# A change to a kernel

A Trainium2 kernel in Tile for eight cores. Each change is traced through the code before it is run; then its result is given, and at the end why.

## The inputs

From the reference program:

~~~python
D_MODEL = 1024
BATCH = 1
SEQ = 2048
DEPTH = 1
DN_HEADS = 4
DN_HEAD_DIM = 128
DN_WIDTH = DN_HEADS * DN_HEAD_DIM
DN_QKV_WIDTH = 3 * DN_WIDTH
DN_CONV = 4
DN_CHUNK = 64
SWA_HEADS = 8
SWA_KV_HEADS = 2
SWA_HEAD_DIM = 64
SWA_GROUP = SWA_HEADS // SWA_KV_HEADS
SWA_WIDTH = SWA_HEADS * SWA_HEAD_DIM
SWA_KV_WIDTH = SWA_KV_HEADS * SWA_HEAD_DIM
WINDOW = 128
SWA_BLOCK = 128
REL_BUCKETS = 32
REL_MAX_DIST = 128
N_BRANCHES = 2
D_FF = ((8 * D_MODEL // 3 + 255) // 256) * 256
D_IN = DN_QKV_WIDTH + DN_WIDTH + 2 * DN_HEADS + SWA_WIDTH + 2 * SWA_KV_WIDTH + N_BRANCHES * D_MODEL
EPS = 1e-6
kernel_name = "hybrid_gdn_swa_gated_merge"
_drawn_inputs = setup_float32
def setup_float32(seed: int = 0) -> dict:
    key = jax.random.key(0)
    ks = jax.random.split(key, 20)
    f32 = jnp.float32
    L = DEPTH
    def nrm(k, shape, scale):
        return jax.random.normal(k, shape, f32) * scale
    dt = jnp.exp(jax.random.uniform(ks[5], (L, DN_HEADS), f32, math.log(1e-3), math.log(1e-1)))
    return {
        "x": nrm(ks[0], (BATCH, SEQ, D_MODEL), 1.0),
        "attn_norm": 1.0 + nrm(ks[1], (L, D_MODEL), 0.02),
        "w_in": nrm(ks[2], (L, D_MODEL, D_IN), D_MODEL ** -0.5),
        "dn_conv": nrm(ks[3], (L, DN_CONV, DN_QKV_WIDTH), DN_CONV ** -0.5),
        "dn_a_log": jnp.log(jax.random.uniform(ks[4], (L, DN_HEADS), f32, 1.0, 16.0)),
        "dn_dt_bias": dt + jnp.log(-jnp.expm1(-dt)),
        "dn_out_norm": 1.0 + nrm(ks[6], (L, DN_HEAD_DIM), 0.02),
        "swa_q_norm": 1.0 + nrm(ks[7], (L, SWA_HEAD_DIM), 0.02),
        "swa_k_norm": 1.0 + nrm(ks[8], (L, SWA_HEAD_DIM), 0.02),
        "swa_sinks": nrm(ks[9], (L, SWA_HEADS), 0.5),
        "rel_bias": nrm(ks[10], (REL_BUCKETS, SWA_HEADS), 0.1),
        "w_branch_dn": nrm(ks[11], (L, DN_WIDTH, D_MODEL), DN_WIDTH ** -0.5),
        "w_branch_swa": nrm(ks[12], (L, SWA_WIDTH, D_MODEL), SWA_WIDTH ** -0.5),
        "w_out": nrm(ks[13], (L, D_MODEL, D_MODEL), D_MODEL ** -0.5),
        "ffn_norm": 1.0 + nrm(ks[14], (L, D_MODEL), 0.02),
        "w_gate": nrm(ks[15], (L, D_MODEL, D_FF), D_MODEL ** -0.5),
        "w_up": nrm(ks[16], (L, D_MODEL, D_FF), D_MODEL ** -0.5),
        "w_down": nrm(ks[17], (L, D_FF, D_MODEL), D_FF ** -0.5),
    }
def setup_float32(seed=0):
    import zlib
    import numpy as np
    out = dict(_drawn_inputs(seed))
    spreads = {}
    factors = {'attn_norm': 4.384,
     'dn_out_norm': 8.0,
     'swa_q_norm': 8.0,
     'swa_k_norm': 8.0,
     'swa_sinks': 200.0,
     'rel_bias': 24.277,
     'ffn_norm': 13.859}
    for name, (base, spread) in spreads.items():
        noise = np.random.default_rng([zlib.crc32(name.encode()), seed]).standard_normal(out[name].shape)
        drawn = base * np.exp(spread * noise) if base else spread * noise
        out[name] = __import__('jax').numpy.asarray(drawn.astype(out[name].dtype))
    for name, factor in factors.items():
        out[name] = (out[name] * factor).astype(out[name].dtype)
    return out
def setup_inputs():
    return {k: jnp.asarray(v).astype(jnp.bfloat16) for k, v in setup_float32(0).items()}
~~~

## The kernel

This version passes the check below. Parts that the changes do not touch are left out, as marked.

~~~python
import math
import numpy as np
import concourse.bass as bass
from concourse import mybir
F32 = mybir.dt.float32
BF = mybir.dt.bfloat16
I32 = mybir.dt.int32
AF = mybir.ActivationFunctionType
ALU = mybir.AluOpType
AX = mybir.AxisListType
NEG = -1.0e30
GROUPS = [list(range(8))]
NFT = 22
WB = 6
def input_shard_spec():
    return {}
def _bucket(dist):
    n = np.maximum(dist, 0)
    nf = np.maximum(n, 1).astype(np.float32)
    large = 16 + (np.log(nf / np.float32(16)) / np.float32(math.log(128 / 16)) * np.float32(16)).astype(np.int32)
    return np.where(n < 16, n, np.minimum(large, 31))
def _consts():
    i = np.arange(128)
    r, c = i[:, None], i[None, :]
    blk = lambda n: ((r // n) == (c // n)).astype(np.float32)
    ident = np.eye(128, dtype=np.float32)
    u_incl = (r <= c).astype(np.float32)
    m_incl = np.where(r <= c, 0.0, NEG).astype(np.float32)
    m_strict = np.where(r < c, 0.0, NEG).astype(np.float32)
    f32 = np.concatenate([ident, u_incl, m_incl, m_strict], axis=1)
    bm = np.concatenate([blk(16), blk(32) - blk(16), blk(64) - blk(32), blk(128) - blk(64), ident[::-1]], axis=1)
    one = np.zeros((32, 384), np.float32)
# ... lines 33 to 37 left out
    for k in range(8):
        per[k, k] = 1.0
        per[k, 8] = 1.0 if k > 0 else 0.0
        per[k, 9] = 0.0 if k > 0 else NEG
    return f32, bm, one, row, per
def kernel(tc, ins, outs):
    nc = tc.nc
    out = outs[0]
    V, A, P, T = nc.vector, nc.scalar, nc.gpsimd, nc.tensor
# ... lines 47 to 53 left out
    w_in = ins["w_in"]
    pid = nc.partition_id()
    from contextlib import ExitStack
    with ExitStack() as es:
        cst = es.enter_context(tc.sbuf_pool(name="cst", bufs=1))
        wp = es.enter_context(tc.sbuf_pool(name="wp", bufs=1))
        sb = es.enter_context(tc.sbuf_pool(name="sb", bufs=1))
        tmp = es.enter_context(tc.sbuf_pool(name="tmp", bufs=2))
        dram = es.enter_context(tc.tile_pool(name="dram", bufs=1, space=bass.MemoryType.DRAM))
# ... lines 63 to 65 left out
        def big(name, shape=None, dt=F32):
            return pbig.tile(shape or [128, 512], dt, name=name, tag="big")
        def dnp(name, shape=None, dt=F32):
            return pdn.tile(shape or [128, 512], dt, name=name, tag="dn")
        def attp(name, shape=None, dt=F32):
            return patt.tile(shape or [128, 512], dt, name=name, tag="att")
        xs = sb.tile([128, 3, 1024], BF, name="xs")
        start = (pid * 256 + 1920) % 2048
        nc.sync.dma_start(
            out=xs[:, 1:3, :], in_=x[0, bass.ds(pid * 256, 256), :].rearrange("(t p) d -> p t d", p=128)
        )
        nc.sync.dma_start(out=xs[:, 0, :], in_=x[0, bass.ds(start, 128), :])
        gB = cst.tile([128, 1024], BF, name="gB")
        P.dma_start(out=gB[:], in_=ins["attn_norm"][0:1, :].partition_broadcast(128))
        gB2 = cst.tile([128, 1024], BF, name="gB2")
        def wtile(src, c0, n, name):
            t = wp.tile([128, 8, n], BF, name=name, tag="w" if n > 8 else "wba", bufs=WB if n > 8 else 1)
            nc.sync.dma_start(out=t[:], in_=src[0, :, c0 : c0 + n].rearrange("(k p) c -> p k c", p=128))
            return t
        w_ba = wtile(w_in, 2048, 8, "w_ba")
        w_k = wtile(w_in, 512, 512, "w_k")
        w_v = wtile(w_in, 1024, 512, "w_v")
        w_q = wtile(w_in, 0, 512, "w_q")
        kf32 = cst.tile([128, 512], F32, name="kf32")
        P.dma_start(out=kf32[:], in_=t_f32[:, :])
# ... lines 91 to 94 left out
        per = cst.tile([128, 16], F32, name="per")
        P.dma_start(out=per[:], in_=t_per[bass.ds(pid, 1), :].partition_broadcast(128))
        ident = cst.tile([128, 128], BF, name="ident")
        V.tensor_copy(out=ident[:], in_=idf)
        small = cst.tile([64, 128], BF, name="small")
# ... lines 100 to 102 left out
        P.dma_start(out=small[48:49, :], in_=ins["dn_out_norm"][0:1, :])
# ... lines 104 to 106 left out
        hd = cst.tile([128, 16], BF, name="hd")
        P.dma_start(out=hd[:, 0:4], in_=ins["dn_a_log"][0:1, :].partition_broadcast(128))
        P.dma_start(out=hd[:, 4:8], in_=ins["dn_dt_bias"][0:1, :].partition_broadcast(128))
        P.dma_start(out=hd[:, 8:16], in_=ins["swa_sinks"][0:1, :].partition_broadcast(128))
        bm = cst.tile([128, 5, 128], BF, name="bm")
        P.dma_start(out=bm[:], in_=t_bm[:, :].rearrange("p (m c) -> p m c", m=5))
        P.dma_start(out=gB2[:], in_=ins["ffn_norm"][0:1, :].partition_broadcast(128))
        pst = dnp("pst", [128, 64], BF)
        T.transpose(pst[:, 0:51], small[0:51, :], ident[0:51, 0:51])
        colv = cst.tile([128, 64], F32, name="colv")
        V.tensor_copy(out=colv[:, 0:51], in_=pst[:, 0:51])
        hdf = cst.tile([128, 16], F32, name="hdf")
        V.tensor_copy(out=hdf[:], in_=hd[:])
        kg = cst.tile([128, 1], F32, name="kg")
        V.tensor_scalar(out=kg[:], in0=colv[:, 49:50], scalar1=colv[:, 50:51], scalar2=0.125, op0=ALU.mult, op1=ALU.mult)
        eps = cst.tile([128, 1], F32, name="eps")
        V.memset(eps[:], 1e-6)
        onec = cst.tile([128, 1], BF, name="onec")
        V.memset(onec[:], 1.0)
        def rsqrt(o, v, n, nm):
            yi = tmp.tile([128, n], I32, name=f"yi_{nm}", tag=f"yi{n}")
            V.tensor_scalar(
                out=yi[:], in0=v.bitcast(I32), scalar1=-0.5, scalar2=1597463007.0, op0=ALU.mult, op1=ALU.add
            )
            y = yi[:].bitcast(F32)
            for it in range(2):
                t = tmp.tile([128, n], F32, name=f"nt_{nm}{it}", tag=f"nt{n}")
                V.tensor_tensor(out=t[:], in0=y, in1=y, op=ALU.mult)
                V.scalar_tensor_tensor(out=t[:], in0=t[:], scalar=-0.5, in1=v, op0=ALU.mult, op1=ALU.mult)
                dst = o if it == 1 else y
                V.scalar_tensor_tensor(out=dst, in0=t[:], scalar=1.5, in1=y, op0=ALU.add, op1=ALU.mult)
        ss = sb.tile([128, 3], F32, name="ss")
        rstd = sb.tile([128, 3], F32, name="rstd")
        for t in range(3):
            junk = tmp.tile([128, 1024], BF, name=f"junk{t}", tag="xn", bufs=3)
            A.activation(out=junk[:], in_=xs[:, t, :], func=AF.Square, accum_out=ss[:, t : t + 1])
        V.tensor_scalar(out=ss[:], in0=ss[:], scalar1=1.0 / 1024, scalar2=1e-6, op0=ALU.mult, op1=ALU.add)
        rsqrt(rstd[:], ss[:], 3, "x")
        V.tensor_scalar(out=rstd[:, 0:1], in0=rstd[:, 0:1], scalar1=per[:, 8:9], scalar2=None, op0=ALU.mult)
        hT = sb.tile([128, 8, 384], BF, name="hT", tag="hT")
        for t in (1, 2, 0):
            xn = tmp.tile([128, 1024], BF, name=f"xn{t}", tag="xn", bufs=3)
            V.scalar_tensor_tensor(
                out=xn[:], in0=xs[:, t, :], scalar=rstd[:, t : t + 1], in1=gB[:], op0=ALU.mult, op1=ALU.mult
            )
            pt = big(f"pxt{t}", [128, 8, 128], BF)
            for k in range(8):
                T.transpose(pt[:, k, :], xn[:, k * 128 : k * 128 + 128], ident[:])
# ... lines 155 to 164 left out
        ab = sb.tile([128, 2, 8], F32, name="ab")
        V.tensor_scalar(out=ab[:, :, 0:4], in0=pba[:, :, 0:4], scalar1=-1.0, scalar2=None, op0=ALU.mult)
        for t in range(2):
            V.tensor_tensor(out=ab[:, t, 4:8], in0=pba[:, t, 4:8], in1=hdf[:, 4:8], op=ALU.add)
        sp = sb.tile([128, 2, 8], F32, name="sp")
        V.tensor_scalar(out=sp[:], in0=ab[:], scalar1=-1.0, scalar2=None, op0=ALU.mult)
        V.tensor_tensor(out=sp[:], in0=sp[:], in1=ab[:], op=ALU.min)
        A.activation(out=sp[:], in_=sp[:], func=AF.Exp)
        A.activation(out=sp[:], in_=sp[:], func=AF.Ln, bias=1.0)
        V.scalar_tensor_tensor(out=sp[:], in0=ab[:], scalar=0.0, in1=sp[:], op0=ALU.max, op1=ALU.add)
        nea = sb.tile([128, 4], F32, name="nea")
        A.activation(out=nea[:], in_=hdf[:, 0:4], func=AF.Exp)
        gneg = sb.tile([128, 2, 4], F32, name="gneg")
# ... lines 178 to 182 left out
        def conv_part(nm, w, base, order):
            dst = sb.tile([128, 4, 256], BF, name=f"{nm}T", tag="dD" if nm == "v" else f"{nm}T")
            raw[nm] = dst
            for h in order:
                ct = base + h
                ps = big(f"pc_{nm}{h}")
                for k in range(8):
                    T.matmul(
                        ps[:, 0:259], lhsT=w[:, k, h * 128 : h * 128 + 128], rhs=hT[:, k, 125:384], start=k == 0, stop=k == 7
                    )
                acc = tmp.tile([128, 256], F32, name=f"acc_{nm}{h}", tag="acc", bufs=4)
# ... lines 194 to 199 left out
                A.activation(out=dst[:, h, :], in_=acc[:], func=AF.Silu)
            return dst
        kT = conv_part("k", w_k, 4, range(4))
        vT = conv_part("v", w_v, 8, range(4))
        qT = conv_part("q", w_q, 0, range(4))
        sz = sb.tile([128, 2, 512], BF, name="sz")
        for t in range(2):
            ps = big(f"pz{t}")
            for k in range(8):
                T.matmul(ps[:], lhsT=hT[:, k, 128 + t * 128 : 256 + t * 128], rhs=w_z[:, k, :], start=k == 0, stop=k == 7)
            A.activation(out=sz[:, t, :], in_=ps[:], func=AF.Silu)
        ksq = tmp.tile([128, 4, 256], BF, name="ksq", tag="xn", bufs=3)
        V.tensor_tensor(out=ksq[:], in0=kT[:], in1=kT[:], op=ALU.mult)
        pss = dnp("pss", [128, 2, 4])
        for t in range(2):
            for h in range(4):
                T.matmul(
                    pss[:, t, h : h + 1], lhsT=ksq[:, h, t * 128 : t * 128 + 128], rhs=onec[:], start=True, stop=True
                )
        lnk = sb.tile([128, 2, 4], F32, name="lnk")
        A.activation(out=lnk[:], in_=pss[:], func=AF.Ln, bias=eps[:])
        V.tensor_scalar(out=lnk[:], in0=lnk[:], scalar1=-0.5, scalar2=None, op0=ALU.mult)
        lna = sb.tile([128, 2, 4], F32, name="lna")
        V.scalar_tensor_tensor(out=lna[:], in0=sp[:, :, 0:4], scalar=-0.5, in1=lnk[:], op0=ALU.mult, op1=ALU.add)
        sbeta = sb.tile([128, 2, 4], F32, name="sbeta")
        A.activation(out=sbeta[:], in_=sp[:, :, 0:4], func=AF.Exp, scale=-0.5)
        pgc = dnp("pgc", [128, 2, 4])
        T.matmul(pgc[:], lhsT=uinc, rhs=gneg[:], start=True, stop=True)
        gc = sb.tile([128, 2, 4], F32, name="gc")
        V.tensor_copy(out=gc[:], in_=pgc[:])
        s_kbe = sb.tile([128, 2, 4], F32, name="s_kbe")
        V.tensor_tensor(out=s_kbe[:], in0=lna[:], in1=gc[:], op=ALU.add)
        A.activation(out=s_kbe[:], in_=s_kbe[:], func=AF.Exp)
        e1s = sb.tile([128, 2, 4], F32, name="e1s")
        V.tensor_tensor(out=e1s[:], in0=lna[:], in1=gc[:], op=ALU.subtract)
        e2s = sb.tile([128, 2, 4], F32, name="e2s")
        V.tensor_tensor(out=e2s[:], in0=lnk[:], in1=gc[:], op=ALU.subtract)
        egc = sb.tile([128, 2, 4, 128], BF, name="egc")
        egl = sb.tile([128, 2, 4], F32, name="egl")
        s_kd = sb.tile([128, 2, 4], F32, name="s_kd")
        E1 = sb.tile([128, 2, 4, 128], BF, name="E1", tag="dA")
        E2 = sb.tile([128, 2, 4, 128], BF, name="E2")
        rhs = sb.tile([128, 2, 4, 256], BF, name="rhs")
        kd = sb.tile([128, 2, 4, 128], BF, name="kd")
        Bm = sb.tile([128, 2, 4, 128], BF, name="Bm", tag="dB")
        Am = sb.tile([128, 2, 4, 128], BF, name="Am", tag="dC")
        qkT = sb.tile([128, 2, 4, 128], BF, name="qkT")
        uw = sb.tile([128, 2, 4, 256], BF, name="uw")
        gB_l = sb.tile([128, 2, 4, 128], F32, name="gB_l", tag="L4", bufs=2)
        V.tensor_copy(out=gB_l[:], in_=gneg[:].unsqueeze(3).to_broadcast([128, 2, 4, 128]))
        aB_l = sb.tile([128, 2, 4, 128], F32, name="aB_l", tag="L4", bufs=2)
        V.tensor_copy(out=aB_l[:], in_=lna[:].unsqueeze(3).to_broadcast([128, 2, 4, 128]))
        bch = lambda ap, n: ap.unsqueeze(2).to_broadcast([128, 4, n])
        for t in range(2):
            ts = slice(t * 128, t * 128 + 128)
            pg = dnp(f"pg{t}", [128, 4, 128])
            for h in range(4):
                T.matmul(pg[:, h, :], lhsT=gB_l[:, t, h, :], rhs=uinc, start=True, stop=True)
            gcB = tmp.tile([128, 4, 128], F32, name=f"gcB{t}", tag="f2k", bufs=4)
            V.tensor_copy(out=gcB[:], in_=pg[:])
            A.activation(out=egc[:, t], in_=gcB[:], func=AF.Exp)
            A.activation(out=egl[:, t, :], in_=gcB[:, :, 127], func=AF.Exp)
            V.tensor_tensor(out=s_kd[:, t, :], in0=e2s[:, t, :], in1=gcB[:, :, 127], op=ALU.add)
            A.activation(out=s_kd[:, t, :], in_=s_kd[:, t, :], func=AF.Exp)
            pa = dnp(f"pa{t}", [128, 4, 128])
            for h in range(4):
                T.matmul(pa[:, h, :], lhsT=aB_l[:, t, h, :], rhs=idf, start=True, stop=True)
            x1 = tmp.tile([128, 4, 128], F32, name=f"x1{t}", tag="f2k", bufs=4)
            x2_ = tmp.tile([128, 4, 128], F32, name=f"x2{t}", tag="f2k", bufs=4)
            for h in range(4):
                V.scalar_tensor_tensor(
                    out=x1[:, h, :], in0=gcB[:, h, :], scalar=e1s[:, t, h : h + 1], in1=mstr, op0=ALU.add, op1=ALU.add
                )
                V.scalar_tensor_tensor(
                    out=x2_[:, h, :], in0=gcB[:, h, :], scalar=e2s[:, t, h : h + 1], in1=minc, op0=ALU.add, op1=ALU.add
                )
            V.tensor_tensor(out=x1[:], in0=x1[:], in1=pa[:], op=ALU.add)
            A.activation(out=E1[:, t], in_=x1[:], func=AF.Exp)
            A.activation(out=E2[:, t], in_=x2_[:], func=AF.Exp)
            pk = dnp(f"pk{t}", [128, 4, 128], BF)
            for h in range(4):
                T.transpose(pk[:, h, :], kT[:, h, ts], ident[:])
            V.tensor_tensor(out=rhs[:, t, :, 128:256], in0=pk[:], in1=bch(s_kbe[:, t, :], 128), op=ALU.mult)
            V.tensor_tensor(out=kd[:, t], in0=pk[:], in1=bch(s_kd[:, t, :], 128), op=ALU.mult)
            pv = dnp(f"pv{t}", [128, 4, 128], BF)
            for h in range(4):
                T.transpose(pv[:, h, :], vT[:, h, ts], ident[:])
            V.tensor_tensor(out=rhs[:, t, :, 0:128], in0=pv[:], in1=bch(sbeta[:, t, :], 128), op=ALU.mult)
            pgr = dnp(f"pgr{t}", [128, 4, 128])
            for h in range(4):
                T.matmul(pgr[:, h, :], lhsT=kT[:, h, ts], rhs=kT[:, h, ts], start=True, stop=True)
            V.tensor_tensor(out=Bm[:, t], in0=pgr[:], in1=E1[:, t], op=ALU.mult)
            pat = dnp(f"pat{t}", [128, 4, 128], BF)
            for h in range(4):
                T.transpose(pat[:, h, :], Bm[:, t, h, :], ident[:])
            A.activation(out=Am[:, t], in_=pat[:], func=AF.Copy)
        mk = lambda i: bm[:, i, :].unsqueeze(1).to_broadcast([128, 4, 128])
        idb = ident[:].unsqueeze(1).to_broadcast([128, 4, 128])
        def dt_(nm, t):
            return tmp.tile([128, 4, 128], BF, name=f"{nm}{t}", tag="inv", bufs=16)
        def mm4(ps, l, r):
            for h in range(4):
                T.matmul(ps[:, h, :], lhsT=l[:, h, :], rhs=r[:, h, :], start=True, stop=True)
        Yf = {}
        for t in range(2):
            Bp, Ap = dt_("B0", t), dt_("A0", t)
            V.tensor_tensor(out=Bp[:], in0=Bm[:, t], in1=mk(0), op=ALU.mult)
            P.tensor_tensor(out=Ap[:], in0=Am[:, t], in1=mk(0), op=ALU.mult)
            Y, X = dt_("Y0", t), dt_("X0", t)
            V.tensor_tensor(out=Y[:], in0=idb, in1=Bp[:], op=ALU.subtract)
            P.tensor_tensor(out=X[:], in0=idb, in1=Ap[:], op=ALU.subtract)
            for s in range(3):
                pB = dnp(f"pB{t}{s}", [128, 4, 128])
                mm4(pB, Ap, Bp)
                pA = dnp(f"pA{t}{s}", [128, 4, 128])
                mm4(pA, Bp, Ap)
                Bn, An = dt_(f"B{s + 1}", t), dt_(f"A{s + 1}", t)
                V.tensor_copy(out=Bn[:], in_=pB[:])
                A.activation(out=An[:], in_=pA[:], func=AF.Copy)
                pY = dnp(f"pY{t}{s}", [128, 4, 128])
                mm4(pY, An, Y)
                pX = dnp(f"pX{t}{s}", [128, 4, 128])
                mm4(pX, Bn, X)
                Yn, Xn = dt_(f"Y{s + 1}", t), dt_(f"X{s + 1}", t)
                V.tensor_tensor(out=Yn[:], in0=pY[:], in1=Y[:], op=ALU.add)
                V.tensor_tensor(out=Xn[:], in0=pX[:], in1=X[:], op=ALU.add)
                Y, X, Bp, Ap = Yn, Xn, Bn, An
            for s in range(1, 4):
# ... lines 328 to 331 left out
                Z = dt_("Z", t)
# ... lines 333 to 337 left out
                if s < 3:
# ... lines 339 to 341 left out
                    W = dt_("W", t)
# ... lines 343 to 347 left out
                    X = Xn
                Y = Yn
            Yf[t] = Y
            for hp in range(2):
# ... lines 352 to 355 left out
                V.tensor_tensor(
                    out=uw[:, t, hp * 2 : hp * 2 + 2, :], in0=pu[:],
                    in1=sbeta[:, t, hp * 2 : hp * 2 + 2].unsqueeze(2).to_broadcast([128, 2, 256]), op=ALU.mult,
                )
        MT = sb.tile([128, 2, 4, 128], BF, name="MT")
        M1 = sb.tile([128, 4, 128], BF, name="M1")
        N1 = sb.tile([128, 4, 128], BF, name="N1")
        snd = sb.tile([128, 2, 4, 128], BF, name="snd")
        for t in range(2):
            pm = dnp(f"pm{t}", [128, 4, 128])
            for h in range(4):
                T.matmul(pm[:, h, :], lhsT=uw[:, t, h, 128:256], rhs=kd[:, t, h, :], start=True, stop=True)
            for h in range(4):
                V.scalar_tensor_tensor(
# ... lines 370 to 372 left out
        for h in range(4):
            T.matmul(pm1[:, h, :], lhsT=kd[:, 0, h, :], rhs=uw[:, 0, h, 128:256], start=True, stop=True)
        for h in range(4):
            V.scalar_tensor_tensor(
# ... lines 377 to 379 left out
        for h in range(4):
            T.matmul(pn1[:, h, :], lhsT=kd[:, 0, h, :], rhs=uw[:, 0, h, 0:128], start=True, stop=True)
        A.activation(out=N1[:], in_=pn1[:], func=AF.Copy)
        pnt = dnp("pnt", [128, 4, 128])
        for h in range(4):
            T.matmul(pnt[:, h, :], lhsT=MT[:, 1, h, :], rhs=N1[:, h, :], start=True, stop=False)
            T.matmul(pnt[:, h, :], lhsT=kd[:, 1, h, :], rhs=uw[:, 1, h, 0:128], start=False, stop=True)
        A.activation(out=snd[:, 0], in_=pnt[:], func=AF.Copy)
        pmt = dnp("pmt", [128, 4, 128])
        for h in range(4):
            T.matmul(pmt[:, h, :], lhsT=M1[:, h, :], rhs=MT[:, 1, h, :], start=True, stop=True)
        V.tensor_copy(out=snd[:, 1], in_=pmt[:])
        every = sb.tile([128, 8, 1024], BF, name="every", tag="LA")
        with tc.collective(replica_groups=GROUPS, shared_outs=[every[:]], sems=1) as cc:
            (recv,) = cc.sems
            inc = cc.remote_dma_broadcast_einops(
                every[:], snd[:].rearrange("p a h c -> p (a h c)"), remote_sem=recv, repeat="R p f -> S p R f"
            )
            cc.wait_inc(recv, inc, acquire=[every[:]])
        ev = lambda r, a, h: every[:, r, a * 512 + h * 128 : a * 512 + h * 128 + 128]
        qsq = tmp.tile([128, 4, 256], BF, name="qsq", tag="xn", bufs=3)
        V.tensor_tensor(out=qsq[:], in0=qT[:], in1=qT[:], op=ALU.mult)
# ... lines 402 to 407 left out
        qss = sb.tile([128, 2, 4], F32, name="qss")
        rqs = sb.tile([128, 2, 4], F32, name="rqs")
        V.tensor_scalar(out=qss[:], in0=psq[:], scalar1=128.0, scalar2=128e-6, op0=ALU.mult, op1=ALU.add)
        rsqrt(rqs[:], qss[:], 8, "q") if False else None
        rq2 = sb.tile([128, 8], F32, name="rq2")
        rsqrt(rq2[:], qss[:].rearrange("p a b -> p (a b)"), 8, "q")
        QeT = sb.tile([128, 2, 4, 128], BF, name="QeT", tag="dA")
        for t in range(2):
            ts = slice(t * 128, t * 128 + 128)
            pq = dnp(f"pq{t}", [128, 4, 128])
            for h in range(4):
                T.matmul(pq[:, h, :], lhsT=kT[:, h, ts], rhs=qT[:, h, ts], start=True, stop=True)
            V.tensor_tensor(out=qkT[:, t], in0=pq[:], in1=E2[:, t], op=ALU.mult)
            qg = tmp.tile([128, 4, 128], BF, name=f"qg{t}", tag="t1k", bufs=8)
            P.tensor_tensor(out=qg[:], in0=qT[:, :, ts], in1=egc[:, t], op=ALU.mult)
            pe = dnp(f"pe{t}", [128, 4, 128])
            for h in range(4):
                T.matmul(pe[:, h, :], lhsT=uw[:, t, h, 128:256], rhs=qkT[:, t, h, :], start=True, stop=True)
            V.tensor_tensor(out=QeT[:, t], in0=qg[:], in1=pe[:], op=ALU.subtract)
        one = cst.tile([32, 384], BF, name="one")
        P.dma_start(out=one[:], in_=t_one[:, :])
        relb = cst.tile([32, 8], BF, name="relb")
        P.dma_start(out=relb[:], in_=ins["rel_bias"][:, :])
        rowm = cst.tile([8, 384], F32, name="rowm")
        P.dma_start(out=rowm[:], in_=t_row[:, :])
        pb = attp("pb", [8, 384])
        T.matmul(pb[:], lhsT=relb[:], rhs=one[:], start=True, stop=True)
        brow = cst.tile([8, 384], BF, name="brow")
        V.tensor_tensor(out=brow[:], in0=pb[:], in1=rowm[:], op=ALU.add)
        dbias = dram.tile([8, 384], BF, name="dbias")
        P.dma_start(out=dbias[:], in_=brow[:])
        biasA = sb.tile([128, 8, 256], BF, name="biasA", tag="b4", bufs=2)
        src = dbias[:]
        biasR = sb.tile([128, 8, 256], BF, name="biasR", tag="sqm")
        P.dma_start(out=biasR[:], in_=bass.AP(src.tensor, src.offset, [[1, 128], [384, 8], [1, 256]]))
        for c in range(4):
            pj = attp(f"pj{c}", [128, 2, 256])
            T.matmul(pj[:], lhsT=bm[:, 4, :], rhs=biasR[:, 2 * c : 2 * c + 2, :], start=True, stop=True)
            V.tensor_copy(out=biasA[:, 2 * c : 2 * c + 2, :], in_=pj[:])
        biasB = sb.tile([128, 8, 256], BF, name="biasB", tag="b4", bufs=2)
        V.tensor_scalar(out=biasB[:, :, 0:128], in0=biasA[:, :, 0:128], scalar1=per[:, 9:10], scalar2=None, op0=ALU.add)
        V.tensor_copy(out=biasB[:, :, 128:256], in_=biasA[:, :, 128:256])
        v_sb = sb.tile([128, 3, 128], BF, name="v_sb")
        kTz = sb.tile([128, 2, 2, 384], BF, name="kTz")
        P.memset(kTz[:], 0.0)
        sst = sb.tile([128, 22], F32, name="sst")
        srs = sb.tile([128, 22], F32, name="srs")
        sk_r = sb.tile([128, 3, 128], F32, name="sk_r")
        for t in (1, 2, 0):
            ps = big(f"pskv{t}")
            for k in range(8):
                T.matmul(ps[:, 0:256], lhsT=hT[:, k, t * 128 : t * 128 + 128], rhs=w_skv[:, k, :], start=k == 0, stop=k == 7)
            V.tensor_copy(out=v_sb[:, t, :], in_=ps[:, 128:256])
            A.activation(out=sk_r[:, t, :], in_=ps[:, 0:128], func=AF.Copy)
        sq_r = sb.tile([128, 2, 512], F32, name="sq_r", tag="sqm")
        for t in range(2):
            ps = big(f"psq{t}")
            for k in range(8):
                T.matmul(ps[:], lhsT=hT[:, k, 128 + t * 128 : 256 + t * 128], rhs=w_sq[:, k, :], start=k == 0, stop=k == 7)
            A.activation(out=sq_r[:, t, :], in_=ps[:], func=AF.Copy)
        for t in range(2):
            s2 = tmp.tile([128, 512], F32, name=f"s2q{t}", tag="f2k", bufs=4)
            P.tensor_tensor(out=s2[:], in0=sq_r[:, t, :], in1=sq_r[:, t, :], op=ALU.mult)
            V.tensor_reduce(
                out=sst[:, t * 8 : t * 8 + 8], in_=s2[:].rearrange("p (g d) -> p g d", d=64), axis=AX.X, op=ALU.add
            )
        s2k = tmp.tile([128, 384], F32, name="s2k", tag="f2k", bufs=4)
# ... lines 475 to 477 left out
        V.tensor_reduce(out=sst[:, 16:22], in_=s2k[:].rearrange("p (g d) -> p g d", d=64), axis=AX.X, op=ALU.add)
        V.tensor_scalar(out=sst[:], in0=sst[:], scalar1=1.0 / 64, scalar2=1e-6, op0=ALU.mult, op1=ALU.add)
        rsqrt(srs[:], sst[:], 22, "s")
        qTs = sb.tile([128, 4, 256], BF, name="qTs")
        for t in range(2):
            qn = tmp.tile([128, 8, 64], BF, name=f"qn{t}", tag="t1k", bufs=8)
# ... lines 484 to 491 left out
        for t in (1, 2, 0):
            kn = tmp.tile([128, 2, 2, 64], BF, name=f"kn{t}", tag="kn")
# ... lines 494 to 506 left out
        m8 = sb.tile([128, 2, 8], F32, name="m8")
        nm8 = sb.tile([128, 2, 8], F32, name="nm8")
        den = sb.tile([128, 2, 8], F32, name="den")
        yTs = sb.tile([128, 4, 256], BF, name="yTs")
        for n in range(2):
            po = attp(f"po{n}")
            bias = biasB if n == 0 else biasA
            for j in range(4):
                g = j // 2
# ... lines 516 to 520 left out
                pr = tmp.tile([128, 2, 256], BF, name=f"pr{n}{j}", tag="t1k", bufs=8)
                for hh in range(2):
                    h = 2 * j + hh
                    lg = tmp.tile([128, 256], F32, name=f"lg{n}{h}", tag="acc", bufs=4)
# ... lines 525 to 536 left out
                pT = tmp.tile([128, 2, 2, 128], BF, name=f"pT{n}{j}", tag="t1k", bufs=8)
                V.tensor_copy(out=pT[:], in_=pt[:])
                for hh in range(2):
                    h = 2 * j + hh
                    for s in range(2):
                        T.matmul(
                            po[:, h * 64 : h * 64 + 64], lhsT=pT[:, hh, s, :], rhs=v_sb[:, n + s, g * 64 : g * 64 + 64],
                            start=s == 0, stop=s == 1,
                        )
            es8 = tmp.tile([128, 8], F32, name=f"es{n}", tag="es8")
            V.tensor_tensor(out=es8[:], in0=hdf[:, 8:16], in1=nm8[:, n, :], op=ALU.add)
            A.activation(out=es8[:], in_=es8[:], func=AF.Exp)
            V.tensor_tensor(out=es8[:], in0=es8[:], in1=den[:, n, :], op=ALU.add)
            V.reciprocal(es8[:], es8[:])
            ys = tmp.tile([128, 8, 64], BF, name=f"ys{n}", tag="t1k", bufs=8)
            V.tensor_tensor(
                out=ys[:], in0=po[:].rearrange("p (g d) -> p g d", d=64),
                in1=es8[:].unsqueeze(2).to_broadcast([128, 8, 64]), op=ALU.mult,
            )
            pt = attp(f"pyt{n}", [128, 4, 128], BF)
            for j in range(4):
                T.transpose(pt[:, j, :], ys[:, 2 * j : 2 * j + 2, :].rearrange("p a d -> p (a d)"), ident[:])
            A.activation(out=yTs[:, :, n * 128 : n * 128 + 128], in_=pt[:], func=AF.Copy)
        def wgrp(src, rows, c0, n, name):
            kk = rows // 128
            t = wp.tile([128, kk, n], BF, name=name, tag="w", bufs=WB)
            nc.sync.dma_start(out=t[:], in_=src[:, c0 : c0 + n].rearrange("(k p) c -> p k c", p=128))
            return t
        tg0 = sb.tile([128, 8, 256], BF, name="tg0")
        tg1 = sb.tile([128, 8, 256], BF, name="tg1", tag="L4", bufs=2)
        tg = [tg0, tg1]
        wg1 = [wgrp(w_in[0], 1024, 3848 + 512 * i, 512, f"wg1_{i}") for i in range(2)]
        w_bs = wgrp(ins["w_branch_swa"][0], 512, 0, 1024, "w_bs")
        wg0 = [wgrp(w_in[0], 1024, 2824 + 512 * i, 512, f"wg0_{i}") for i in range(2)]
        w_bd = wgrp(ins["w_branch_dn"][0], 512, 0, 1024, "w_bd")
        w_o = [wgrp(ins["w_out"][0], 1024, 512 * i, 512, f"w_o{i}") for i in range(2)]
        ms = sb.tile([128, 8, 256], BF, name="ms", tag="sqm")
        for br in (1, 0):
            wg = wg1 if br else wg0
            for np_ in range(4):
                ps = big(f"pgt{br}{np_}", [128, 2, 256])
                for q in range(2):
                    nt = np_ * 2 + q
                    for k in range(8):
                        T.matmul(
                            ps[:, q, :], lhsT=wg[nt // 4][:, k, (nt % 4) * 128 : (nt % 4) * 128 + 128], rhs=hT[:, k, 128:384],
                            start=k == 0, stop=k == 7,
                        )
                A.activation(out=tg[br][:, np_ * 2 : np_ * 2 + 2, :], in_=ps[:], func=AF.Tanh, scale=0.5)
        for np_ in range(4):
            ps = big(f"pbs{np_}", [128, 2, 256])
            for q in range(2):
                nt = np_ * 2 + q
                for k in range(4):
                    T.matmul(
                        ps[:, q, :], lhsT=w_bs[:, k, nt * 128 : nt * 128 + 128], rhs=yTs[:, k, :], start=k == 0, stop=k == 3
                    )
            V.scalar_tensor_tensor(
                out=ms[:, np_ * 2 : np_ * 2 + 2, :], in0=tg1[:, np_ * 2 : np_ * 2 + 2, :], scalar=1.0, in1=ps[:],
                op0=ALU.add, op1=ALU.mult,
            )
        sel = sb.tile([128, 8, 128], BF, name="sel", tag="dD")
        for j in range(1, 8):
            P.tensor_scalar(out=sel[:, j, :], in0=ident[:], scalar1=per[:, j : j + 1], scalar2=None, op0=ALU.mult)
        Sin_p = patt.tile([128, 512], F32, name="Sin_p", tag="att")
        S = every[:, 0, 0:512]
        for j in range(1, 8):
# ... lines 604 to 609 left out
            Sn = tmp.tile([128, 512], BF, name=f"S{j}", tag="t1k", bufs=8)
            V.tensor_tensor(out=Sn[:], in0=pS[:].rearrange("p h c -> p (h c)"), in1=every[:, j, 0:512], op=ALU.add)
            S = Sn[:]
        St = sb.tile([128, 2, 4, 128], BF, name="St", tag="dB")
        V.tensor_copy(out=St[:, 0].rearrange("p h c -> p (h c)"), in_=Sin_p[:])
# ... lines 615 to 617 left out
        V.tensor_tensor(out=St[:, 1], in0=pS[:], in1=N1[:], op=ALU.add)
        oss = sb.tile([128, 2, 4], F32, name="oss")
        ofac = sb.tile([128, 8], F32, name="ofac")
        yTd = sb.tile([128, 4, 256], BF, name="yTd", tag="dC")
        pos = []
        for t in range(2):
            po = dnp(f"pod{t}", [128, 4, 128])
            for h in range(4):
                T.matmul(po[:, h, :], lhsT=qkT[:, t, h, :], rhs=uw[:, t, h, 0:128], start=True, stop=False)
                T.matmul(po[:, h, :], lhsT=QeT[:, t, h, :], rhs=St[:, t, h, :], start=False, stop=True)
            osb = tmp.tile([128, 4, 128], F32, name=f"osb{t}", tag="f2k", bufs=4)
            V.tensor_tensor(out=osb[:], in0=po[:], in1=bch(rq2[:, t * 4 : t * 4 + 4], 128), op=ALU.mult)
            osq = tmp.tile([128, 4, 128], F32, name=f"osq{t}", tag="f2k", bufs=4)
# ... lines 631 to 633 left out
        V.tensor_scalar(out=oss[:], in0=oss[:], scalar1=1.0 / 128, scalar2=1e-6, op0=ALU.mult, op1=ALU.add)
        rsqrt(ofac[:], oss[:].rearrange("p a b -> p (a b)"), 8, "o")
        for t in range(2):
            yd = tmp.tile([128, 4, 128], BF, name=f"yd{t}", tag="t1k", bufs=8)
            for h in range(4):
                V.scalar_tensor_tensor(
                    out=yd[:, h, :], in0=pos[t][:, h, :], scalar=ofac[:, t * 4 + h : t * 4 + h + 1],
                    in1=sz[:, t, h * 128 : h * 128 + 128], op0=ALU.mult, op1=ALU.mult,
                )
            pt = dnp(f"pyd{t}", [128, 4, 128], BF)
            for h in range(4):
                T.transpose(pt[:, h, :], yd[:, h, :], ident[:])
            V.tensor_scalar(
                out=yTd[:, :, t * 128 : t * 128 + 128], in0=pt[:], scalar1=colv[:, 48:49], scalar2=None, op0=ALU.mult
            )
        mT = sb.tile([128, 8, 256], BF, name="mT", tag="hT")
        for np_ in range(4):
            ps = big(f"pbd{np_}", [128, 2, 256])
            for q in range(2):
                nt = np_ * 2 + q
                for k in range(4):
                    T.matmul(
                        ps[:, q, :], lhsT=w_bd[:, k, nt * 128 : nt * 128 + 128], rhs=yTd[:, k, :], start=k == 0, stop=k == 3
                    )
            mt_ = tmp.tile([128, 2, 256], BF, name=f"mt{np_}", tag="t1k", bufs=8)
            V.scalar_tensor_tensor(
                out=mt_[:], in0=tg0[:, np_ * 2 : np_ * 2 + 2, :], scalar=1.0, in1=ps[:], op0=ALU.add, op1=ALU.mult
            )
            V.tensor_tensor(out=mT[:, np_ * 2 : np_ * 2 + 2, :], in0=mt_[:], in1=ms[:, np_ * 2 : np_ * 2 + 2, :], op=ALU.add)
        x2 = [sb.tile([128, 1024], F32, name=f"x2_{t}", tag="L4", bufs=2) for t in range(2)]
        ss2 = sb.tile([128, 2, 2], F32, name="ss2")
        r2 = sb.tile([128, 2], F32, name="r2")
        h2T = sb.tile([128, 8, 256], BF, name="h2T", tag="b4", bufs=2)
        for t in range(2):
            for nh in range(2):
                ps = big(f"pwo{t}{nh}")
                for k in range(8):
                    T.matmul(
                        ps[:], lhsT=mT[:, k, t * 128 : t * 128 + 128], rhs=w_o[nh][:, k, :], start=k == 0, stop=k == 7
                    )
                xv = x2[t][:, nh * 512 : nh * 512 + 512]
                V.scalar_tensor_tensor(
                    out=xv, in0=ps[:], scalar=0.5, in1=xs[:, 1 + t, nh * 512 : nh * 512 + 512], op0=ALU.mult, op1=ALU.add
                )
                junk = tmp.tile([128, 512], BF, name=f"jk{t}{nh}", tag="xn", bufs=3)
                A.activation(out=junk[:], in_=xv, func=AF.Square, accum_out=ss2[:, t, nh : nh + 1])
            s1 = tmp.tile([128, 1], F32, name=f"s1{t}", tag="s1")
            V.tensor_tensor(out=s1[:], in0=ss2[:, t, 0:1], in1=ss2[:, t, 1:2], op=ALU.add)
            V.tensor_scalar(out=s1[:], in0=s1[:], scalar1=1.0 / 1024, scalar2=1e-6, op0=ALU.mult, op1=ALU.add)
            rsqrt(r2[:, t : t + 1], s1[:], 1, f"h{t}")
            h2 = tmp.tile([128, 1024], BF, name=f"h2{t}", tag="xn", bufs=3)
            V.scalar_tensor_tensor(out=h2[:], in0=x2[t][:], scalar=r2[:, t : t + 1], in1=gB2[:], op0=ALU.mult, op1=ALU.mult)
            pt = big(f"ph2{t}", [128, 8, 128], BF)
            for k in range(8):
                T.transpose(pt[:, k, :], h2[:, k * 128 : k * 128 + 128], ident[:])
            V.tensor_copy(out=h2T[:, :, t * 128 : t * 128 + 128], in_=pt[:])
        aT = sb.tile([128, NFT, 256], BF, name="aT", tag="LA")
        for fp in range(NFT // 2):
            wgu = wp.tile([128, 2, 8, 256], BF, name=f"wgu{fp}", tag="w", bufs=WB)
            nc.sync.dma_start(
                out=wgu[:, 0], in_=ins["w_gate"][0, :, fp * 256 : fp * 256 + 256].rearrange("(k p) c -> p k c", p=128)
            )
            nc.sync.dma_start(
                out=wgu[:, 1], in_=ins["w_up"][0, :, fp * 256 : fp * 256 + 256].rearrange("(k p) c -> p k c", p=128)
            )
            for q in range(2):
                ft = fp * 2 + q
                ps = big(f"pf{ft}", [128, 2, 256])
                for gu in range(2):
                    for k in range(8):
                        T.matmul(
                            ps[:, gu, :], lhsT=wgu[:, gu, k, q * 128 : q * 128 + 128], rhs=h2T[:, k, :], start=k == 0, stop=k == 7
                        )
                sg = tmp.tile([128, 256], F32, name=f"sg{ft}", tag="acc", bufs=4)
                A.activation(out=sg[:], in_=ps[:, 0, :], func=AF.Silu)
                V.tensor_tensor(out=aT[:, ft, :], in0=sg[:], in1=ps[:, 1, :], op=ALU.mult)
        wd = []
        for c in range(6):
            n = 4 if c < 5 else 2
            w = wp.tile([128, 4, 1024], BF, name=f"wd{c}", tag="w", bufs=WB)
            nc.sync.dma_start(
                out=w[:, 0:n, :], in_=ins["w_down"][0, c * 512 : c * 512 + n * 128, :].rearrange("(k p) c -> p k c", p=128)
            )
            wd.append(w)
        for t in range(2):
            for nh in range(2):
                ps = big(f"pd{t}{nh}")
                for ft in range(NFT):
                    T.matmul(
                        ps[:], lhsT=aT[:, ft, t * 128 : t * 128 + 128], rhs=wd[ft // 4][:, ft % 4, nh * 512 : nh * 512 + 512],
                        start=ft == 0, stop=ft == NFT - 1,
                    )
                ob = tmp.tile([128, 512], BF, name=f"ob{t}{nh}", tag="t1k", bufs=8)
                V.tensor_tensor(out=ob[:], in0=ps[:], in1=x2[t][:, nh * 512 : nh * 512 + 512], op=ALU.add)
                rc = wp.tile([128, 8, 512], BF, name=f"rc{t}{nh}", tag="w", bufs=WB)
                with tc.collective(replica_groups=GROUPS, shared_outs=[rc[:]], sems=1) as cc:
                    (recv,) = cc.sems
                    inc = cc.remote_dma_broadcast_einops(rc[:], ob[:], remote_sem=recv, repeat="R p f -> S p R f")
                    cc.wait_inc(recv, inc, acquire=[rc[:]])
                nc.scalar.dma_start(
                    out=out[0].rearrange("(r t p) d -> p r t d", t=2, p=128)[:, :, t, nh * 512 : nh * 512 + 512], in_=rc[:]
                )
~~~

## The check

Each version is built for the chip and then run in the instruction-level simulator with its race detector on. The run must end, and the outputs must be finite and agree with the reference within bounds. A version can fail by a data race, a semaphore race, a deadlock, NaN or inf, wrong values, a read of memory that it has not written, or a refusal by the build. The simulator fills memory that was never written with NaN and refuses most reads of bytes that still belong to an earlier tile. Tile gives a tile its slot at its first write; tiles of one tag take their slots in the order in which the code first writes them, while other ready work may be reordered; a deadlock over slots is found when the kernel is built.

## Change 1, to the kernel above

~~~diff
--- before.py
+++ after.py
@@ -2,6 +2,7 @@
 import numpy as np
 import concourse.bass as bass
 from concourse import mybir
+from concourse.libnrt import PhysicalAddress, get_dma_mask_from_physical, logical_to_physical_core_id
 F32 = mybir.dt.float32
 BF = mybir.dt.bfloat16
 I32 = mybir.dt.int32
@@ -239,12 +240,13 @@
         s_kd = sb.tile([128, 2, 4], F32, name="s_kd")
         E1 = sb.tile([128, 2, 4, 128], BF, name="E1", tag="dA")
         E2 = sb.tile([128, 2, 4, 128], BF, name="E2")
-        rhs = sb.tile([128, 2, 4, 256], BF, name="rhs")
+        ruw = sb.tile([128, 2, 2, 4, 256], BF, name="ruw", tag="rc1")
+        rhs = ruw[:, 0]
+        uw = ruw[:, 1]
         kd = sb.tile([128, 2, 4, 128], BF, name="kd")
         Bm = sb.tile([128, 2, 4, 128], BF, name="Bm", tag="dB")
         Am = sb.tile([128, 2, 4, 128], BF, name="Am", tag="dC")
         qkT = sb.tile([128, 2, 4, 128], BF, name="qkT")
-        uw = sb.tile([128, 2, 4, 256], BF, name="uw")
         gB_l = sb.tile([128, 2, 4, 128], F32, name="gB_l", tag="L4", bufs=2)
         V.tensor_copy(out=gB_l[:], in_=gneg[:].unsqueeze(3).to_broadcast([128, 2, 4, 128]))
         aB_l = sb.tile([128, 2, 4, 128], F32, name="aB_l", tag="L4", bufs=2)
@@ -295,8 +297,11 @@
             A.activation(out=Am[:, t], in_=pat[:], func=AF.Copy)
         mk = lambda i: bm[:, i, :].unsqueeze(1).to_broadcast([128, 4, 128])
         idb = ident[:].unsqueeze(1).to_broadcast([128, 4, 128])
+        invb = sb.tile([128, 2, 8, 4, 128], BF, name="invb", tag="rc3")
+        icnt = [0, 0]
         def dt_(nm, t):
-            return tmp.tile([128, 4, 128], BF, name=f"{nm}{t}", tag="inv", bufs=16)
+            icnt[t] += 1
+            return invb[:, t, icnt[t] % 8]
         def mm4(ps, l, r):
             for h in range(4):
                 T.matmul(ps[:, h, :], lhsT=l[:, h, :], rhs=r[:, h, :], start=True, stop=True)
@@ -436,7 +441,8 @@
         V.tensor_tensor(out=brow[:], in0=pb[:], in1=rowm[:], op=ALU.add)
         dbias = dram.tile([8, 384], BF, name="dbias")
         P.dma_start(out=dbias[:], in_=brow[:])
-        biasA = sb.tile([128, 8, 256], BF, name="biasA", tag="b4", bufs=2)
+        bias2 = sb.tile([128, 2, 8, 256], BF, name="bias2", tag="rc2")
+        biasA = bias2[:, 0]
         src = dbias[:]
         biasR = sb.tile([128, 8, 256], BF, name="biasR", tag="sqm")
         P.dma_start(out=biasR[:], in_=bass.AP(src.tensor, src.offset, [[1, 128], [384, 8], [1, 256]]))
@@ -444,7 +450,7 @@
             pj = attp(f"pj{c}", [128, 2, 256])
             T.matmul(pj[:], lhsT=bm[:, 4, :], rhs=biasR[:, 2 * c : 2 * c + 2, :], start=True, stop=True)
             V.tensor_copy(out=biasA[:, 2 * c : 2 * c + 2, :], in_=pj[:])
-        biasB = sb.tile([128, 8, 256], BF, name="biasB", tag="b4", bufs=2)
+        biasB = bias2[:, 1]
         V.tensor_scalar(out=biasB[:, :, 0:128], in0=biasA[:, :, 0:128], scalar1=per[:, 9:10], scalar2=None, op0=ALU.add)
         V.tensor_copy(out=biasB[:, :, 128:256], in_=biasA[:, :, 128:256])
         v_sb = sb.tile([128, 3, 128], BF, name="v_sb")
@@ -562,9 +568,9 @@
             t = wp.tile([128, kk, n], BF, name=name, tag="w", bufs=WB)
             nc.sync.dma_start(out=t[:], in_=src[:, c0 : c0 + n].rearrange("(k p) c -> p k c", p=128))
             return t
-        tg0 = sb.tile([128, 8, 256], BF, name="tg0")
-        tg1 = sb.tile([128, 8, 256], BF, name="tg1", tag="L4", bufs=2)
-        tg = [tg0, tg1]
+        tgs = sb.tile([128, 2, 8, 256], BF, name="tgs", tag="rc0")
+        tg = [tgs[:, 0], tgs[:, 1]]
+        tg0, tg1 = tg
         wg1 = [wgrp(w_in[0], 1024, 3848 + 512 * i, 512, f"wg1_{i}") for i in range(2)]
         w_bs = wgrp(ins["w_branch_swa"][0], 512, 0, 1024, "w_bs")
         wg0 = [wgrp(w_in[0], 1024, 2824 + 512 * i, 512, f"wg0_{i}") for i in range(2)]
@@ -663,7 +669,7 @@
         x2 = [sb.tile([128, 1024], F32, name=f"x2_{t}", tag="L4", bufs=2) for t in range(2)]
         ss2 = sb.tile([128, 2, 2], F32, name="ss2")
         r2 = sb.tile([128, 2], F32, name="r2")
-        h2T = sb.tile([128, 8, 256], BF, name="h2T", tag="b4", bufs=2)
+        h2T = sb.tile([128, 8, 256], BF, name="h2T", tag="sqm")
         for t in range(2):
             for nh in range(2):
                 ps = big(f"pwo{t}{nh}")
@@ -707,6 +713,10 @@
                 sg = tmp.tile([128, 256], F32, name=f"sg{ft}", tag="acc", bufs=4)
                 A.activation(out=sg[:], in_=ps[:, 0, :], func=AF.Silu)
                 V.tensor_tensor(out=aT[:, ft, :], in0=sg[:], in1=ps[:, 1, :], op=ALU.mult)
+        rc0 = sb.tile([128, 7, 512], BF, name="rc0", tag="rc0")
+        rc1 = sb.tile([128, 7, 512], BF, name="rc1", tag="rc1")
+        rc2 = sb.tile([128, 7, 512], BF, name="rc2", tag="rc2")
+        rc3 = sb.tile([128, 7, 512], BF, name="rc3", tag="rc3")
         wd = []
         for c in range(6):
             n = 4 if c < 5 else 2
@@ -715,21 +725,35 @@
                 out=w[:, 0:n, :], in_=ins["w_down"][0, c * 512 : c * 512 + n * 128, :].rearrange("(k p) c -> p k c", p=128)
             )
             wd.append(w)
-        for t in range(2):
-            for nh in range(2):
-                ps = big(f"pd{t}{nh}")
+        rcs = [rc0, rc1, rc2, rc3]
+        orow = out[0].rearrange("(r t p) d -> p r t d", t=2, p=128)
+        groups = [(0, 0, 512, 0, 0), (0, 512, 512, 1, 0), (1, 0, 512, 2, 0), (1, 512, 256, 3, 0), (1, 768, 256, 3, 256)]
+        with tc.collective(replica_groups=GROUPS, shared_outs=[r[:] for r in rcs], sems=len(groups)) as cc:
+            for gi, (t, c0, n, ri, off) in enumerate(groups):
+                ps = big(f"pd{gi}")
                 for ft in range(NFT):
                     T.matmul(
-                        ps[:], lhsT=aT[:, ft, t * 128 : t * 128 + 128], rhs=wd[ft // 4][:, ft % 4, nh * 512 : nh * 512 + 512],
+                        ps[:, 0:n], lhsT=aT[:, ft, t * 128 : t * 128 + 128], rhs=wd[ft // 4][:, ft % 4, c0 : c0 + n],
                         start=ft == 0, stop=ft == NFT - 1,
                     )
-                ob = tmp.tile([128, 512], BF, name=f"ob{t}{nh}", tag="t1k", bufs=8)
-                V.tensor_tensor(out=ob[:], in0=ps[:], in1=x2[t][:, nh * 512 : nh * 512 + 512], op=ALU.add)
-                rc = wp.tile([128, 8, 512], BF, name=f"rc{t}{nh}", tag="w", bufs=WB)
-                with tc.collective(replica_groups=GROUPS, shared_outs=[rc[:]], sems=1) as cc:
-                    (recv,) = cc.sems
-                    inc = cc.remote_dma_broadcast_einops(rc[:], ob[:], remote_sem=recv, repeat="R p f -> S p R f")
-                    cc.wait_inc(recv, inc, acquire=[rc[:]])
-                nc.scalar.dma_start(
-                    out=out[0].rearrange("(r t p) d -> p r t d", t=2, p=128)[:, :, t, nh * 512 : nh * 512 + 512], in_=rc[:]
-                )
+                ob = tmp.tile([128, n], BF, name=f"ob{gi}", tag="t1k", bufs=8)
+                V.tensor_tensor(out=ob[:], in0=ps[:, 0:n], in1=x2[t][:, c0 : c0 + n], op=ALU.add)
+                rc = rcs[ri]
+                for arm in tc.SwitchCoreId([mybir.EngineType.Pool], n=512):
+                    rank = arm.logical % 8
+                    chip = arm.logical - rank
+                    phys = [logical_to_physical_core_id(chip + r, arm.node_id_4, trn_type="TRN2") for r in range(8)]
+                    if rank == 0:
+                        total = sum(get_dma_mask_from_physical(phys[r], phys[0]).bit_count() for r in range(1, 8))
+                        if gi == 0:
+                            cc.wait_entry_barrier(synchronizes=[r[:] for r in rcs])
+                        cc.wait_inc(cc.sems[gi], total, acquire=[rc[:, :, off : off + n]])
+                    else:
+                        cc.remote_dma(
+                            rc[:, rank - 1, off : off + n], ob[:], remote_sem=cc.sems[gi],
+                            pid=PhysicalAddress.from_phys(phys[0]).pnc, routing_id=arm.pa.rid,
+                            dma_engine_mask=get_dma_mask_from_physical(phys[rank], phys[0]),
+                        )
+                eng = nc.sync if gi % 2 else nc.scalar
+                eng.dma_start(out=orow[:, 0, t, c0 : c0 + n], in_=ob[:])
+                eng.dma_start(out=orow[:, 1:8, t, c0 : c0 + n], in_=rc[:, :, off : off + n])
~~~

### Trace

1. The hunks, in order.
 - Import: three physical-address helpers.
 - `rhs`, `uw`: become halves of `ruw` [128,2,2,4,256], tag rc1.
 - `dt_`: a rotating view of `invb` [128,2,8,4,128], tag rc3, in place of 16 pool slots.
 - `biasA`, `biasB`: halves of `bias2`, tag rc2.
 - `tg0`, `tg1`: halves of `tgs`, tag rc0; `tg1` leaves L4.
 - `h2T`: moves from b4 to sqm.
 - `rc0`..`rc3`: [128,7,512], tags rc0..rc3.
 - Tail: four all-to-all broadcasts become five groups sent to rank 0, on five semaphores, inside a Pool core switch; the stores are split into own rows and received rows.

2. Does `ruw` preserve its two tenants? `rhs[:, t, :, 128:256]` selects `ruw[:, 0, t, :, 128:256]`, and `uw[:, t, h, ...]` selects `ruw[:, 1, t, h, ...]`. Each half is 2·4·256·2 = 4096 B, so the writes are disjoint. Partition dim 0 is unchanged and later dims stay inside one row, as the Trainium skill's SBUF page requires of engine operands. The V write of `uw` still follows the matmuls that read `rhs`. Closed.

3. Does an eight-way rotation overwrite a live matrix? The counter increments first.
 - For t=0: B0=1, A0=2, Y0=3, X0=4. Trip s=0: B1=5, A1=6, Y1=7, X1=0.
 - Trip s=1: B2=1, A2=2, Y2=3, X2=4. B2 overwrites B0 after `mm4(pB, Ap, Bp)` has read slots 5 and 6. Y2 reads Y1 in slot 7.
 - Trip s=2: B3=5, A3=6, Y3=7, X3=0, made from slots 1 to 4.
 - Half t=1 has its own eight views, so `Yf[0]` survives it.

4. The merge loop is partly left out. Its visible names are `Z` and `W`, with the new Y and X. If it has two further temporaries per trip, the six views of the first trip are 1..6, and the next trip takes 7,0,1,2,3,4. An old Y in slot 4 is met only by the new X, eight allocations later; an old X in slot 6 is not met in that trip. A collision needs a longer lifetime, which no printed line shows. Nothing to follow further.

5. The other moved tenants.
 - `biasR`, `sq_r`, `ms` and `h2T` are each 4096 B in the single sqm slot. `h2T` is first written after `mT` has consumed `ms`, and `mT` feeds the matmuls that make `h2T`, so the wait points backwards.
 - L4 now holds `gB_l`, `aB_l`, then both `x2` tiles, two at a time.
 - `tgs`, `bias2`, `ruw` and `invb` have their last reads before the final collective. No slot cycle appears.

6. Does it fit? Old: rhs 4096, uw 4096, inv 16384, b4 8192, tg0 4096, together 36864 B. New: 8192 + 16384 + 8192 + 8192 = 40960 B. Growth is 4096 B. Printed tiles, with 32 B padding:
 - cst 11552; wp 6·8192 + 128 = 49280.
 - sb 80256 outside the rc tags, plus 40960, gives 121216.
 - tmp 384 + 384 + 6144 + 4096 + 8192 + 8192 + 1024 + 64 + 64 = 28544.
 Total 210592 B. The Trainium skill's SBUF page gives about 208 KiB usable. The printed sum leaves about 2,200 B; tiles in unseen lines cannot be counted.

7. The `rc` tiles need 7·512·2 = 7168 B, below the 8192 or 16384 B of their slots. They no longer occupy `w` slots, so six `wd` tiles fill WB = 6 exactly and no gather buffer has to wait for `wd`.

8. The five groups: t=0 covers 0..511 and 512..1023; t=1 covers 0..511, 512..767 and 768..1023. All 1024 columns of both tiles are covered once. Groups 3 and 4 share `rc3` in columns 0..255 and 256..511, disjoint. `ps[:, 0:n]` spans at most 512 fp32, one PSUM bank. `start=ft == 0` and `stop=ft == NFT - 1` still delimit one accumulation group, and each group has its own `pd{gi}`.

9. Can one semaphore wait be met by another group's increments? Each sender uses `cc.sems[gi]`, and rank 0 waits on the same index, one group per semaphore. The target is `sum(get_dma_mask_from_physical(phys[r], phys[0]).bit_count() ...)` over r=1..7, using the masks the senders pass. This counts completions per participating engine, consistent with a DMA's semaphore counting engines. All seven contributions are needed to reach the sum, so no slice can be missing.

10. Can a sender overwrite rank 0's `tgs` while rank 0 still reads it? Senders carry no printed entry wait. Rank 0 calls `cc.wait_entry_barrier(synchronizes=...)` once, at `gi == 0`. The collective declares `shared_outs` for all four tiles, and a collective has ready signals for which peers wait. Previously the broadcast relied on the same declaration without a printed barrier. On that reading `remote_dma` holds the sender, and the explicit call supplies the wait in the arm that sends nothing. The skill does not define this call, so some risk stays.

11. Are indices right on rank 0? Sender r writes `rc[:, r - 1, ...]`, giving 0..6 for r=1..7. The stores put `ob` in `orow[:, 0]` and slot r−1 in `orow[:, 1:8]` at r. Rows are `(r t p)`, 256 per rank, matching `pid * 256`. Rank 0's output is complete. The received-row store follows `wait_inc(..., acquire=...)` of the same slice; the own-row store reads `ob` after its V write.

12. What do ranks 1 to 7 store? They take the `else` arm and receive nothing, yet the two `dma_start` lines are outside the switch. Their `orow[:, 0]` gets their own rows, and their `orow[:, 1:8]` gets unreceived `rc` bytes. Are those NaN? The first 7168 B of each slot were filled earlier: `tgs` by Tanh, `ruw` by `rhs` and `uw`, `bias2` by both biases, `invb` by seven full 1024 B views. The old bytes are finite, with masks near −1e30. Those outputs are wrong if they are compared.

13. Would that read be refused as an earlier tile's bytes? The tiles are declared in `shared_outs` on every core, and the traced program holds one `acquire` before the store. Whether ownership passes on a core that skips that arm is not settled by a printed line. Refining step 12: the danger on ranks 1 to 7 is either a refused read or a wrong replica. The layout, with fixed row 0 for own data and seven receive slots, makes rank 0 the sole holder of the result.

14. `ob` reuse: the tile now has n columns in the t1k tag, at most 1024 B, eight slots. Five `ob` tiles take five slots, so no `ob` displaces another that is being sent. The Pool switch separates only Pool work; the stores run on `nc.scalar` for even groups and `nc.sync` for odd ones, and neither uses a cast or transpose.

15. Weighing: rank 0 is coherent in rotation, slots, indices, semaphore totals and stores. The riskiest new access is `eng.dma_start(out=orow[:, 1:8, ...], in_=rc[...])`, closed on rank 0 by `cc.wait_inc(cc.sems[gi], total, ...)` and unclosed on the seven other ranks. If every core's copy is compared, wrong values come first; if ownership is enforced there, a refused read does. The forecast leans to a pass, with the result taken from rank 0, and keeps substantial doubt for those cores and the narrow space margin.

Verdict before the run: it passes the check (chance of passing: 60 in 100).

### Result

The version read memory that it had not written, or went out of bounds.

~~~text
concourse.bass_interp.WorkerFailure: Worker process crashed during simulation: 5 (exit code 1), 8 (exit code 1)
Worker 5 raised RuntimeError: Attempt to read data for sbuf tensor rc0_2348 (id: 252) accessed memory that's potentially conflicting with
- tgs_1390 (line 571, id: 164)
(The other workers' errors are in this exception's `raised`, and on stderr.)
~~~

## Trying a fix

Steps 12 and 13 found it: `rc0_2348` is `rc0`, and `tgs_1390`, made at line 571, is the earlier tenant of tag rc0. Worker 5 receives nothing, yet the unconditional store to `orow[:, 1:8]` reads `rc0`. Only rank 0's arm may store received rows.

~~~diff
--- before.py
+++ after.py
@@ -749,4 +749,5 @@
                             cc.wait_entry_barrier(synchronizes=[r[:] for r in rcs])
                         cc.wait_inc(cc.sems[gi], total, acquire=[rc[:, :, off : off + n]])
+                        P.dma_start(out=orow[:, 1:8, t, c0 : c0 + n], in_=rc[:, :, off : off + n])
                     else:
                         cc.remote_dma(
@@ -757,3 +758,2 @@
                 eng = nc.sync if gi % 2 else nc.scalar
                 eng.dma_start(out=orow[:, 0, t, c0 : c0 + n], in_=ob[:])
-                eng.dma_start(out=orow[:, 1:8, t, c0 : c0 + n], in_=rc[:, :, off : off + n])
~~~

The received rows are now read only in the rank 0 arm, on the Pool queue that the switch covers, and that read waits for its group's count. All five groups are mended, so `rc1` to `rc3` cannot repeat the fault. Pool holds nothing the senders need. The doubts are a DMA waiting inside an arm, and the seven other output copies, which stay incomplete and fail if compared. Chance of passing: 64 in 100.

The patched version passed the check.

With the received-row store moved, no read is refused in any of the five groups; the printed message had shown the refusal for `rc0` alone. It was not run on a chip. The patch gives up the alternation of that store over `nc.sync` and `nc.scalar`: it now runs on Pool. Still open is the shared store to `orow[:, 0]`, which puts ranks 1 to 7's own rows in block 0; the pass does not prove those outputs right.

## Why change 1 failed

The rule is the check's own: most reads of bytes that still belong to an earlier tile are refused, this DMA's among them, on whichever core they run. The padding at the join lets the store's wait pass on a core that received nothing, but it delivers no bytes. Before the change every core received the broadcast into its own `rc` and acquired it, so the store had data on all eight.

On a chip the failing version would run to the store and copy stale bytes of `tgs`, `ruw`, `bias2` and `invb` into row blocks 1 to 7 of the `out` of ranks 1 to 7; block 0 would get the core's own rows in place of rank 0's, so all eight blocks would be wrong there (not run). Whether that harms depends on whether those cores' outputs are used; the patched version stores received rows on rank 0 alone and passed, which suggests that this check does not use them.

The trace in hindsight. Steps 12 and 13 stood at the fault and turned away. Step 12 judged only whether the unreceived bytes were finite and whether those outputs are compared. Step 13 said "Whether ownership passes on a core that skips that arm is not settled by a printed line". The check settles it: on those cores no line writes `rc0` after `tgs`, so the read is refused. Step 15 named the refused read and still leaned to a pass because the result is taken from rank 0; a refused read on any core ends the run, whichever output is compared.

Step 9 treated `wait_inc` as a wait that rank 0 performs; it executes nothing by default, and later accesses of the acquired buffers on that core wait for the count. Step 10 argued "a collective has ready signals", which no printed line shows holding these senders, so it does not close the entry order by itself; the patched version keeps these calls and passed, so the entry order was not the fault.

To carry over. When a receive and its `acquire=` move into one arm of a core switch, check every later read of the receive buffer on each core that takes another arm: if nothing there writes the buffer, the slot still holds its former tenant or was never written, and a wait padded at the join brings no data.
